# A change to a kernel

A Trainium2 kernel in Tile for eight cores. Each change is traced through the code before it is run; then its result is given, and at the end why.

## The inputs

From the reference program:

~~~python
D_MODEL = 1024
BATCH = 1
SEQ = 1024
DEPTH = 1
DA_HEADS = 4
DA_QK_DIM = 64
DA_V_DIM = 2 * DA_QK_DIM
DA_QK_WIDTH = DA_HEADS * 2 * DA_QK_DIM
DA_WIDTH = DA_HEADS * DA_V_DIM
DN_HEADS = 4
DN_K_DIM = 128
DN_V_DIM = 128
DN_WIDTH = DN_HEADS * DN_V_DIM
DN_QKV_WIDTH = DN_HEADS * (2 * DN_K_DIM + DN_V_DIM)
CONV_WIDTH = 4
CHUNK = 64
MIX_WIDTH = DA_WIDTH + DN_WIDTH
D_FF = 4 * D_MODEL
Q_BLOCK = 128
EPS = 1e-6
IN_WIDTH = 2 * DA_QK_WIDTH + DA_WIDTH + DN_QKV_WIDTH + DN_WIDTH + 2 * DN_HEADS
SPLIT_1 = DA_QK_WIDTH
SPLIT_2 = SPLIT_1 + DA_QK_WIDTH
SPLIT_3 = SPLIT_2 + DA_WIDTH
SPLIT_4 = SPLIT_3 + DN_QKV_WIDTH
SPLIT_5 = SPLIT_4 + DN_WIDTH
SPLIT_6 = SPLIT_5 + DN_HEADS
kernel_name = "hymba_diffattn_gdn_sqrelu"
_drawn_inputs = setup_float32
def setup_float32(seed: int = 0) -> dict:
    key = jax.random.key(0)
    ks = jax.random.split(key, 20)
    f32 = jnp.float32
    nrm = lambda k, shape, s: jax.random.normal(k, shape, f32) * s
    dt = jnp.exp(jax.random.uniform(ks[12], (DEPTH, DN_HEADS), f32, math.log(1e-3), math.log(1e-1)))
    return {
        "x": jax.random.normal(ks[0], (BATCH, SEQ, D_MODEL), f32),
        "norm1_w": 1.0 + nrm(ks[1], (DEPTH, D_MODEL), 0.02),
        "w_in": nrm(ks[2], (DEPTH, D_MODEL, IN_WIDTH), D_MODEL ** -0.5),
        "lambda_q1": nrm(ks[3], (DEPTH, DA_QK_DIM), 0.1),
        "lambda_k1": nrm(ks[4], (DEPTH, DA_QK_DIM), 0.1),
        "lambda_q2": nrm(ks[5], (DEPTH, DA_QK_DIM), 0.1),
        "lambda_k2": nrm(ks[6], (DEPTH, DA_QK_DIM), 0.1),
        "q_norm_w": 1.0 + nrm(ks[7], (DEPTH, DA_QK_DIM), 0.02),
        "k_norm_w": 1.0 + nrm(ks[8], (DEPTH, DA_QK_DIM), 0.02),
        "da_out_norm_w": 1.0 + nrm(ks[9], (DEPTH, DA_V_DIM), 0.02),
        "conv_w": nrm(ks[10], (DEPTH, CONV_WIDTH, DN_QKV_WIDTH), CONV_WIDTH ** -0.5),
        "A_log": jnp.log(jax.random.uniform(ks[11], (DEPTH, DN_HEADS), f32, 1.0, 16.0)),
        "dt_bias": dt + jnp.log(-jnp.expm1(-dt)),
        "dn_out_norm_w": 1.0 + nrm(ks[13], (DEPTH, DN_V_DIM), 0.02),
        "w_out": nrm(ks[14], (DEPTH, MIX_WIDTH, D_MODEL), MIX_WIDTH ** -0.5),
        "norm2_w": 1.0 + nrm(ks[15], (DEPTH, D_MODEL), 0.02),
        "w_up": nrm(ks[16], (DEPTH, D_MODEL, D_FF), D_MODEL ** -0.5),
        "w_down": nrm(ks[17], (DEPTH, D_FF, D_MODEL), D_FF ** -0.5),
    }
def setup_float32(seed=0):
    import zlib
    import numpy as np
    out = dict(_drawn_inputs(seed))
    spreads = {}
    factors = {'lambda_q1': 4.156,
     'lambda_k1': 3.019,
     'lambda_q2': 8.0,
     'q_norm_w': 5.334,
     'k_norm_w': 5.876,
     'da_out_norm_w': 5.063,
     'dn_out_norm_w': 7.342,
     'norm2_w': 3.504}
    for name, (base, spread) in spreads.items():
        noise = np.random.default_rng([zlib.crc32(name.encode()), seed]).standard_normal(out[name].shape)
        drawn = base * np.exp(spread * noise) if base else spread * noise
        out[name] = __import__('jax').numpy.asarray(drawn.astype(out[name].dtype))
    for name, factor in factors.items():
        out[name] = (out[name] * factor).astype(out[name].dtype)
    return out
def setup_inputs():
    return {k: jnp.asarray(v).astype(jnp.bfloat16) for k, v in setup_float32(0).items()}
~~~

## The kernel

This version passes the check below. Parts that the changes do not touch are left out, as marked.

~~~python
import numpy as np
import ml_dtypes
from concourse import mybir
import concourse.bass as bass
BF = mybir.dt.bfloat16
F32 = mybir.dt.float32
F16 = mybir.dt.float16
A = mybir.AluOpType
AF = mybir.ActivationFunctionType
X = mybir.AxisListType.X
EPS = 1e-6
NEG = -1e30
# ... lines 13 to 15 left out
def _consts():
    p = np.arange(128)[:, None]
    f = np.arange(128)[None, :]
    h = {"ident": (p == f)}
    h["m1"] = -((f == p + 1) & (p % 2 == 0)).astype(np.float32)
# ... lines 21 to 23 left out
    b = {"ident": (p == f)}
    b["mnq"] = np.where(f >= p, 0.0, NEG)
    b["causal"] = np.where(f <= p, 0.0, NEG)
# ... lines 27 to 30 left out
    cf = np.concatenate([(p <= f), np.ones((128, 128))], 1).astype(np.float32)
    return list(h), cat(h).astype(np.float16), list(b), cat(b).astype(ml_dtypes.bfloat16), cf
def kernel(tc, ins, outs):
    nc = tc.nc
    V, S, G, T = nc.vector, nc.scalar, nc.gpsimd, nc.tensor
    pid = nc.partition_id()
    off = pid * 128 + (pid // 4) * 1024
    hd = pid % 4
    x = ins["x"][0]
    win = ins["w_in"][0]
    out = outs[0][0]
    groups = [list(range(8))]
    hn, ch_np, bn, cb_np, cf_np = _consts()
    with tc.sbuf_pool(name="main", bufs=1) as sb:
# ... lines 45 to 47 left out
        pre_cm = tc.sbuf_pool(name="pre", bufs=1)
        mid = mid_cm.__enter__()
        pre = pre_cm.__enter__()
        xo = mid.tile([128, 1024], BF, name="xo")
        nc.sync.dma_start(out=xo[:], in_=x[bass.ds(pid * 128, 128), :])
        chh = mid.tile([128, ch_np.shape[1]], F16, name="chh")
        cht = nc.inline_tensor(ch_np, name="cht")
        cb = mid.tile([128, cb_np.shape[1]], BF, name="cb")
        cbt = nc.inline_tensor(cb_np, name="cbt")
        cf = mid.tile([128, 256], F32, name="cf")
        pa = sb.tile([20, 128], BF, name="pa")
        pb = sb.tile([12, 128], BF, name="pb")
        wab = sb.tile([128, 8, 8], BF, name="wab")
        adt = sb.tile([128, 2, 4], BF, name="adt")
        lamv = pre.tile([128, 4, 64], BF, name="lamv")
        w = pre.tile([128, 8, 3, 128], BF, name="w")
        S.dma_start(out=pa[0:8, :], in_=ins["norm1_w"][0].rearrange("(k p) -> k p", p=128))
        S.dma_start(out=wab[:], in_=win[:, 3584:3592].rearrange("(k p) c -> p k c", p=128))
        S.dma_start(out=adt[:, 0, :], in_=ins["A_log"][0:1, :].to_broadcast([128, 4]))
        S.dma_start(out=adt[:, 1, :], in_=ins["dt_bias"][0:1, :].to_broadcast([128, 4]))
        nc.sync.dma_start(out=cb[:, 0:128], in_=cbt[:, 0:128])
# ... lines 69 to 79 stand in the diff
        for c in range(2):
            nc.sync.dma_start(out=pb[10:11, c * 64:(c + 1) * 64], in_=ins["q_norm_w"][0:1, :])
            nc.sync.dma_start(out=pb[11:12, c * 64:(c + 1) * 64], in_=ins["k_norm_w"][0:1, :])
        for i, n in enumerate(("lambda_q1", "lambda_k1", "lambda_q2", "lambda_k2")):
            nc.sync.dma_start(out=lamv[:, i, :], in_=ins[n][0:1, :].to_broadcast([128, 64]))
        H = {n: chh[:, i * 128:(i + 1) * 128] for i, n in enumerate(hn)}
        C = {n: cb[:, i * 128:(i + 1) * 128] for i, n in enumerate(bn)}
        ident, identB = H["ident"], C["ident"]
        triF, onesF = cf[:, 0:128], cf[:, 128:256]
        levels = (2, 4, 8, 16, 32, 64)
        D2 = pre.tile([128, 1024], F16, name="D2")
        E2 = pre.tile([128, 1024], F16, name="E2")
        br = pre.tile([128, 1024], F16, name="br")
        sca = pre.tile([128, 4, 8], F32, name="sca")
        gp = pre.tile([128, 2, 8], BF, name="gp")
        ng = pre.tile([128, 3, 8], F32, name="ng")
# ... lines 96 to 101 stand in the diff
        gown = sb.tile([128, 8], F32, name="gown")
        gall = pre.tile([128, 8, 8], F32, name="gall")
        snd = sb.tile([128, 8, 128], BF, name="snd")
        rcv = sb.tile([128, 8, 128], BF, name="rcv")
        par = sb.tile([128, 20], F32, name="par")
        prb = sb.tile([128, 12], F32, name="prb")
        n1, n2, onw, qkw = par[:, 0:8], prb[:, 0:8], prb[:, 8:10], prb[:, 10:12]
        epsc = sb.tile([128, 2], F32, name="epsc")
        V.memset(epsc[:, 0:1], EPS)
        V.memset(epsc[:, 1:2], 1.0)
        P = pre.tile([128, 3, 1027], F16, name="P")
# ... lines 113 to 116 left out
        S.preload_act_table_set("natural_log_exp_and_others")
        with tc.sbuf_pool(name="fr", bufs=1) as wk, tc.psum_pool(name="frp", bufs=1) as ps:
            w16 = wk.tile([128, 8, 384], F16, name="w16")
            wrm = wk.tile([128, 512], BF, name="wrm")
            V.memset(wrm[:], 0.0)
            wps = ps.tile([128, 512], F32, name="wps", tag="pp", bufs=6)
# ... lines 123 to 128 left out
            S.activation(jk[:], xo[:], AF.Square, accum_out=ss[:])
            S.activation(ss[:], ss[:], AF.Ln, bias=epsc[:, 0:1], scale=1.0 / 1024)
            S.activation(ss[:], ss[:], AF.Exp, scale=-0.5)
            pap = ps.tile([128, 20], F32, name="pap", tag="tiny", bufs=1)
# ... lines 133 to 135 left out
            V.tensor_tensor(wab2[:], wab[:], n1.unsqueeze(2).to_broadcast([128, 8, 8]), A.mult)
            xs_ = wk.tile([128, 1024], F16, name="xs_")
            V.tensor_scalar(xs_[:], xo[:], ss[:], None, A.mult)
            tp = ps.tile([128, 8, 128], F16, name="tp", tag="xtp", bufs=1)
            for k in range(8):
                T.transpose(tp[:, k, :], xs_[:, k * 128:(k + 1) * 128], ident)
            for q in range(4):
                if q % 2 == 0:
                    V.tensor_copy(mine[:, 2 * q:2 * q + 2, :], tp[:, 2 * q:2 * q + 2, :])
                else:
                    S.copy(mine[:, 2 * q:2 * q + 2, :], tp[:, 2 * q:2 * q + 2, :])
            ab = ps.tile([128, 8], F32, name="ab", tag="tiny", bufs=1)
# ... lines 148 to 155 stand in the diff
            sp = wk.tile([128, 8], F32, name="sp")
            V.scalar_tensor_tensor(sp[:], xs[:], -1.0, xs[:], A.mult, A.min)
            S.activation(sp[:], sp[:], AF.Exp)
            S.activation(sp[:], sp[:], AF.Ln, bias=epsc[:, 1:2])
            eA = wk.tile([128, 4], F32, name="eA")
# ... lines 161 to 168 stand in the diff
                    incs.append(cc.remote_dma_broadcast_einops(
# ... lines 170 to 181 stand in the diff
                nc.sync.dma_start(out=wo[:, 4 * e:4 * e + 4, :], in_=ins["w_out"][0][512 * e:512 * e + 512, :].rearrange("(k p) c -> p k c", p=128))
            for e in range(NWU):
                nc.sync.dma_start(out=wu[:, :, 512 * e:512 * e + 512], in_=ins["w_up"][0][:, 512 * e:512 * e + 512].rearrange("(k p) c -> p k c", p=128))
# ... lines 185 to 192 stand in the diff
                pp[c] = ps.tile([128, 512], F32, name="pp", tag="pp", bufs=6)
            def pmm(q, js):
                for (j, hf) in js:
# ... lines 196 to 203 stand in the diff
            V.tensor_copy(sp1[:], gall[:, :, bass.ds(hd + 4, 1)])
            V.tensor_copy(gp[:, 0, :], g[:])
            V.tensor_tensor(gp[:, 1, :], g[:], gp[:, 0, :], A.subtract)
            V.tensor_tensor(g[:], gp[:, 0, :], gp[:, 1, :], A.add)
            S.activation(sca[:, 0, :], sp1[:], AF.Exp, scale=-1.0)
            V.tensor_copy(b16[:], sca[:, 0, :])
            cum = ps.tile([128, 2, 8], F32, name="cum", tag="tiny", bufs=1)
            T.matmul(cum[:, 0, :], triF, g[:], start=True, stop=True)
            T.matmul(cum[:, 1, :], onesF, g[:], start=True, stop=True)
            gc = wk.tile([128, 2, 8], F32, name="gc")
            V.tensor_copy(gc[:], cum[:])
            V.tensor_scalar(ng[:, 0, :], gc[:, 0, :], -1.0, None, A.mult)
# ... lines 216 to 221 stand in the diff
            T.matmul(pbp[:], pb[:], identB[0:12, 0:12], start=True, stop=True)
            V.tensor_copy(prb[:], pbp[:])
            for n, c in enumerate(jh):
                pmm(3, [c])
                j, hf = c
                dst = P[:, j, 3 + hf * 512:3 + (hf + 1) * 512]
                if n % 2 == 0:
                    S.copy(dst, pp[c][:])
                else:
                    V.tensor_copy(dst, pp[c][:])
        ms_cm.__exit__(None, None, None)
        ms_cm = tc.manual_schedule(engines={mybir.EngineType.Activation})
        ms_cm.__enter__()
# ... lines 235 to 241 stand in the diff
                qkf = wk.tile([128, 2], F32, name="qkf")
                qT = wk.tile([128, 1024], F16, name="qT")
                kT = wk.tile([128, 1024], F16, name="kT")
                vt = wk.tile([128, 8, 128], F16, name="vt")
                def qknorm(j, hf, dst):
                    hs = slice(hf * 512, (hf + 1) * 512)
                    Pj = P[:, j, 3 + hf * 512:515 + hf * 512]
                    sq = wk.tile([128, 512], BF, name="sq", tag="sq", bufs=2)
                    V.tensor_tensor(sq[:], Pj, Pj, A.mult)
                    sm = bank("sm")
                    T.matmul(sm[:], C["bones"], sq[:], start=True, stop=True)
                    rf = wk.tile([128, 512], F32, name="rf", tag="rf", bufs=2)
                    S.activation(rf[:], sm[:], AF.Ln, bias=epsc[:, 0:1], scale=1.0 / 64)
                    S.activation(rf[:], rf[:], AF.Exp, scale=-0.5)
                    def fin_():
# ... lines 257 to 263 stand in the diff
                    V.tensor_copy(vt[:, 4 * hf:4 * hf + 4, :], pv[:])
                V.tensor_scalar(qkf[:, 0:1], qkw[:, 0:1], 0.125, None, A.mult)
                V.tensor_copy(qkf[:, 1:2], qkw[:, 1:2])
                f1 = qknorm(1, 0, kT)
                f2 = qknorm(1, 1, kT)
                f1()
                f3 = qknorm(0, 1, qT)
                f2()
                vtrans(0)
                f3()
                vtrans(1)
                for i in range(2):
                    V.tensor_tensor(lt[:, i, :], lamv[:, 2 * i, :], lamv[:, 2 * i + 1, :], A.mult)
                V.tensor_reduce(ls[:], lt[:], X, A.add)
                S.activation(ls[:], ls[:], AF.Exp)
                V.memset(sgn[:, 0:1], 1.0)
                V.tensor_tensor(sgn[:, 1:2], ls[:, 1:2], ls[:, 0:1], A.subtract)
                V.tensor_scalar(sgn[:, 1:2], sgn[:, 1:2], -0.2, None, A.add)
                def scores(i):
                    sl = slice(i * 128, (i + 1) * 128)
                    n = (i + 1) * 128
# ... lines 285 to 301 stand in the diff
                    V.reciprocal(li[:], li[:])
# ... lines 303 to 309 stand in the diff
                        ap_ = bank("ap_")
# ... lines 311 to 320 stand in the diff
                    for j in range(i + 1):
                        T.matmul(o, aT[:, j * 128:(j + 1) * 128], vt[:, j, :], start=(j == 0), stop=(j == i))
                    os_ = wk.tile([128, 128], F32, name="os_", tag="os", bufs=2)
                    om = wk.tile([128, 1], F32, name="om", tag="om", bufs=2)
                    S.activation(os_[:], o, AF.Square, accum_out=om[:])
                    S.activation(om[:], om[:], AF.Ln, bias=epsc[:, 0:1], scale=1.0 / 128)
                    S.activation(om[:], om[:], AF.Exp, scale=-0.5)
                    V.tensor_scalar(snd[:, i, :], o, om[:], None, A.mult)
                order = [7, 6, 5, 4, 3, 2, 1, 0]
                sv = {}
                av = {}
                for t in range(10):
                    if t < 8:
                        sv[t] = scores(order[t])
                    if t == 0:
                        qknorm(0, 0, qT)()
# ... lines 337 to 340 left out
        with cond.Else():
            with tc.sbuf_pool(name="dn", bufs=1) as wk, tc.psum_pool(name="dnp", bufs=1) as ps:
                def bank(name, dt=F32, w_=512):
                    return ps.tile([128, w_], dt, name=name, tag="bk", bufs=7)
                def bc4(ap):
                    return ap.unsqueeze(1).to_broadcast([128, 4, 128])
                def v4(ap):
                    return ap.rearrange("p (a b) -> p a b", a=4)
                def pick(ap, s, hi):
                    return ap.rearrange("p (a t s) -> p a t s", t=2, s=s)[:, :, hi, :]
                S.preload_act_table_set("exp_and_others")
                mhalf = wk.tile([128, 1], F32, name="mhalf")
                V.memset(mhalf[:], -0.5)
                hat = wk.tile([128, 3, 1024], F16, name="hat")
                qh, kh, vh = hat[:, 0, :], hat[:, 1, :], hat[:, 2, :]
                qn = wk.tile([128, 1024], F16, name="qn")
                kn = wk.tile([128, 1024], F16, name="kn")
                kb = wk.tile([128, 1024], F16, name="kb")
                uw = wk.tile([128, 8, 256], F16, name="uw")
                QKT = wk.tile([128, 8, 128], F16, name="QKT")
# ... lines 361 to 366 stand in the diff
                        T.matmul(cp[:], cwd[:, 4 * j + t, :], P[:, j, hf * 512 + t:hf * 512 + t + 512], start=(t == 0), stop=(t == 3))
                    th = wk.tile([128, 512], F32, name="th", tag="th", bufs=2)
                    S.activation(th[:], cp[:], AF.Tanh)
                    V.scalar_tensor_tensor(hat[:, j, hf * 512:(hf + 1) * 512], th[:], 1.0, cp[:], A.add, A.mult)
                def decay(b):
                    R2 = bank("R2")
                    for i in range(4):
                        for q in range(2):
# ... lines 375 to 396 stand in the diff
                    rs = wk.tile([128, 4], F32, name="rs", tag="rs", bufs=2)
                    V.tensor_scalar(rs[:], s2[:], EPS, 1.0 if j == 1 else 128.0, A.add, A.mult)
                    rr = wk.tile([128, 4], F16, name="rr", tag="rr", bufs=4)
                    G.tensor_tensor(rr[:], rs[:], mhalf[:].to_broadcast([128, 4]), A.pow)
                    return rr
                def nrm2(b, j, rr):
                    bs = slice(b * 512, (b + 1) * 512)
                    nb = bank("nb")
                    for i in range(4):
                        T.matmul(nb[:, i * 128:(i + 1) * 128], rr[:, i:i + 1].to_broadcast([128, 128]), ident, start=True, stop=True)
                    V.tensor_tensor((kn if j == 1 else qn)[:, bs], hat[:, j, bs], nb[:], A.mult)
                    if j == 1:
                        V.tensor_tensor(kb[:, bs], kn[:, bs], br[:, bs], A.mult)
                st_ = {}
                ls_ = [slice(i * 128, (i + 1) * 128) for i in range(4)]
                css = [[slice((4 * b + i) * 128, (4 * b + i + 1) * 128) for i in range(4)] for b in range(2)]
                def build_k(b):
                    bs = slice(b * 512, (b + 1) * 512)
                    KK = bank("KK")
                    for i in range(4):
# ... lines 417 to 434 stand in the diff
                def build_q(b):
                    qg = st_[b][4]
                    bs = slice(b * 512, (b + 1) * 512)
                    QK = bank("QK")
                    for i in range(4):
# ... lines 440 to 462 stand in the diff
                    Xp = bank("Xp", w_=256)
                    for i in range(4):
                        T.matmul(Xp[:, i * 64:(i + 1) * 64], Ls[s][:, ls_[i]], pick(tm[:, ls_[i]], s, 0), start=True, stop=True)
                    S.copy(pick(xf, s, 0), Xp[:].rearrange("p (a s) -> p a s", s=s))
                def lev_t(b, s):
                    Ls, tt, tm, rhs, qg = st_[b]
                    xf = Xf[s][:, b, :]
                    if s < 64:
                        Tm = bank("Tm", w_=256)
                        for i in range(4):
                            T.matmul(Tm[:, i * 64:(i + 1) * 64], tt[:, ls_[i]], pick(xf[:, ls_[i]], s, 0), start=True, stop=True)
                    Tn = bank("Tn", w_=256)
                    for i in range(4):
                        T.matmul(Tn[:, i * 64:(i + 1) * 64], xf[:, ls_[i]], pick(tt[:, ls_[i]], s, 1), start=True, stop=True)
                    if s < 64:
                        lo = pick(tm[:], s, 0)
                        V.tensor_tensor(lo, Tm[:].rearrange("p (a s) -> p a s", s=s), lo, A.add)
                    up = pick(tt[:], s, 1)
                    V.tensor_tensor(up, Tn[:].rearrange("p (a s) -> p a s", s=s), up, A.add)
                def solve(b):
                    Ls, tt, tm, rhs, qg = st_[b]
                    ch = [4 * b + i for i in range(4)]
                    ls_ = [slice(i * 128, (i + 1) * 128) for i in range(4)]
                    for hp in range(2):
                        up = bank("up")
                        for q in range(2):
                            i = 2 * hp + q
                            T.matmul(up[:, q * 256:(q + 1) * 256], tt[:, ls_[i]], rhs[:, i, :], start=True, stop=True)
                        dst = uw[:, 4 * b + 2 * hp:4 * b + 2 * hp + 2, :].rearrange("p a b -> p (a b)")
                        if hp == 0:
                            S.copy(dst, up[:])
                        else:
# ... lines 495 to 507 stand in the diff
                    sp_[n] = bank("sp_", w_=128)
                    T.matmul(sp_[n][:], kdec[:, n, :], uw[:, n, 0:128], start=True, stop=(n == 0), skip_group_check=True)
                def scan_s(n):
                    st = state[0]
                    if n > 0:
                        T.matmul(sp_[n][:], AT[:, n, :], st[:], start=False, stop=True, skip_group_check=True)
                    new = wk.tile([128, 128], F16, name="st", tag="st", bufs=9)
                    V.tensor_copy(new[:], sp_[n][:])
                    state[0] = new
                    return st
                def outp(n, st):
                    op = bank("op", w_=128)
                    T.matmul(op[:], QKT[:, n, :], uw[:, n, 0:128], start=True, stop=(n == 0))
                    if n > 0:
                        T.matmul(op[:], Qe[:, n, :], st[:], start=False, stop=True)
                    os_ = wk.tile([128, 128], F32, name="os_", tag="os", bufs=2)
                    om = wk.tile([128, 1], F32, name="om", tag="om", bufs=4)
                    S.activation(os_[:], op[:], AF.Square, accum_out=om[:])
                    S.activation(om[:], om[:], AF.Ln, bias=epsc[:, 0:1], scale=1.0 / 128)
                    S.activation(om[:], om[:], AF.Exp, scale=-0.5)
                    def fin_():
                        V.tensor_scalar(snd[:, n, :], op[:], om[:], None, A.mult)
                    return fin_
# ... lines 531 to 585 stand in the diff
                scan_u(1)
                st0 = scan_s(0)
                st1 = scan_s(1)
                o0 = outp(0, st0)
                scan_u(2)
                st2 = scan_s(2)
                solve(1)
                o0()
                o1 = outp(1, st1)
# ... lines 595 to 623 left out
        G.tensor_copy(wu2[0:1, 0, 0:2], rcv[0:1, 0, 0:2])
# ... lines 625 to 630 left out
        with tc.sbuf_pool(name="tl", bufs=1) as wk, tc.psum_pool(name="tlp", bufs=1) as ps:
            zp = ps.tile([128, 512], F32, name="zp", tag="bk", bufs=4)
            for k in range(8):
                T.matmul(zp[:], xob[:, k, :], wz[:, k, :], start=(k == 0), stop=(k == 7))
            wp = ps.tile([128, 512], F32, name="wp", tag="bk", bufs=4)
# ... lines 636 to 640 left out
            V.tensor_tensor(mx[:], rcv[:, 4:8, :], sz[:], A.mult)
            onf = wk.tile([128, 2], F32, name="onf")
            V.tensor_scalar(onf[:, 0:1], onw[:, 0:1], 0.8, None, A.mult)
            V.tensor_copy(onf[:, 1:2], onw[:, 1:2])
            mT = wk.tile([128, 8, 128], BF, name="mT")
            for hf in range(2):
                mp = ps.tile([128, 4, 128], BF, name="mp", tag="tp", bufs=2)
                for i in range(4):
                    T.transpose(mp[:, i, :], (rcv[:, i, :] if hf == 0 else mx[:, i, :]), C["ident"])
                V.tensor_scalar(mT[:, 4 * hf:4 * hf + 4, :], mp[:], onf[:, hf:hf + 1], None, A.mult)
# ... lines 651 to 655 left out
            for hf in range(2):
                hs = slice(hf * 512, (hf + 1) * 512)
                yp = ps.tile([128, 512], F32, name="yp", tag="bk", bufs=4)
                for k in range(8):
                    T.matmul(yp[:], mT[:, k, :], wo[:, k, hs], start=(k == 0), stop=(k == 7))
                V.tensor_tensor(x1[:, hs], yp[:], xo[:, hs], A.add)
                S.copy(x1b[:, hs], x1[:, hs])
                S.activation(u[:, 0:4, :].rearrange("p a b -> p (a b)"), x1[:, hs], AF.Square, accum_out=ssx[:, hf:hf + 1])
                hp = ps.tile([128, 4, 128], BF, name="hp", tag="tp", bufs=2)
                for i in range(4):
                    T.transpose(hp[:, i, :], x1b[:, hf * 512 + i * 128:hf * 512 + (i + 1) * 128], C["ident"])
                V.tensor_tensor(h2[:, 4 * hf:4 * hf + 4, :], hp[:], n2[:, 4 * hf:4 * hf + 4].unsqueeze(2).to_broadcast([128, 4, 128]), A.mult)
            r2s = wk.tile([128, 1], F32, name="r2s")
            V.tensor_tensor(r2s[:], ssx[:, 0:1], ssx[:, 1:2], A.add)
            V.tensor_scalar(r2s[:], r2s[:], 1.0 / 1024, EPS, A.mult, A.add)
            V.reciprocal(r2s[:], r2s[:])
            for m in range(8):
                upp = ps.tile([128, 4, 128], F32, name="upp", tag="bk", bufs=4)
# ... lines 674 to 679 left out
                V.tensor_tensor(u[:, 4 * m:4 * m + 4, :], rl[:], rl[:], A.mult)
            fin = wk.tile([128, 4, 256], BF, name="fin")
            allo = wk.tile([128, 4, 8, 256], BF, name="allo")
            for c in range(4):
                dp = ps.tile([128, 256], F32, name="dp", tag="dp", bufs=2)
                for k in range(32):
                    T.matmul(dp[:], u[:, k, :], wd[:, k, 256 * c:256 * c + 256], start=(k == 0), stop=(k == 31))
                V.scalar_tensor_tensor(fin[:, c, :], dp[:], r2s[:], x1[:, 256 * c:256 * c + 256], A.mult, A.add)
# ... lines 688 to 695 left out
~~~

## The check

Each version is built for the chip and then run in the instruction-level simulator with its race detector on. The run must end, and the outputs must be finite and agree with the reference within bounds. A version can fail by a data race, a semaphore race, a deadlock, NaN or inf, wrong values, a read of memory that it has not written, or a refusal by the build. The simulator fills memory that was never written with NaN and refuses most reads of bytes that still belong to an earlier tile. Tile gives a tile its slot at its first write; tiles of one tag take their slots in the order in which the code first writes them, while other ready work may be reordered; a deadlock over slots is found when the kernel is built.

## Change 1, to the kernel above

~~~diff
--- before.py
+++ after.py
@@ -69,11 +69,8 @@
         nc.sync.dma_start(out=chh[:, 0:128], in_=cht[:, 0:128])
         for j in range(3):
             nc.sync.dma_start(out=pa[8 + 4 * j:12 + 4 * j, :], in_=ins["conv_w"][0][:, bass.ds(hd * 128 + j * 512, 128)])
-        for j in (1, 0, 2):
+        for j in (1, 0):
             nc.sync.dma_start(out=w[:, :, j, :], in_=win[:, bass.ds(off + j * 512, 128)].rearrange("(k p) c -> p k c", p=128))
-        nc.sync.dma_start(out=cf[:], in_=nc.inline_tensor(cf_np, name="cft")[:, :])
-        nc.sync.dma_start(out=cb[:, 128:], in_=cbt[:, 128:])
-        nc.sync.dma_start(out=chh[:, 128:], in_=cht[:, 128:])
         nc.sync.dma_start(out=pb[0:8, :], in_=ins["norm2_w"][0].rearrange("(k p) -> k p", p=128))
         nc.sync.dma_start(out=pb[8:9, :], in_=ins["da_out_norm_w"][0:1, :])
         nc.sync.dma_start(out=pb[9:10, :], in_=ins["dn_out_norm_w"][0:1, :])
@@ -96,6 +93,7 @@
         b16 = pre.tile([128, 8], F16, name="b16")
         cwd = pre.tile([128, 12, 128], F16, name="cwd")
         Xf = {s: pre.tile([128, 2, 512], F16, name="Xf%d" % s) for s in levels}
+        Ls_ = {s: pre.tile([128, 2, 512], F16, name="Ls%d" % s) for s in levels}
         xob = mid.tile([128, 8, 128], BF, name="xob")
         mine = mid.tile([128, 8, 128], F16, name="mine")
         xq = [pre.tile([128, 8, 2, 128], F16, name="xq%d" % q) for q in range(4)]
@@ -148,8 +146,9 @@
             for k in range(8):
                 T.matmul(ab[:], mine[:, k, :], wab2[:, k, :], start=(k == 0), stop=(k == 7))
             warm(8)
-            V.tensor_scalar(w16[:, 0, :], w[:, 0].rearrange("p a b -> p (a b)"), n1[:, 0:1], None, A.mult)
-            V.tensor_scalar(w16[:, 1, :], w[:, 1].rearrange("p a b -> p (a b)"), n1[:, 1:2], None, A.mult)
+            wf = w[:].rearrange("p k a b -> p k (a b)")
+            def fold(k, c0, c1):
+                V.tensor_scalar(w16[:, k, c0:c1], wf[:, k, c0:c1], n1[:, k:k + 1], None, A.mult)
             xs = wk.tile([128, 8], F32, name="xs")
             V.tensor_tensor(xs[:, 0:4], ab[:, 0:4], adt[:, 1, :], A.add)
             V.tensor_scalar(xs[:, 4:8], ab[:, 4:8], -1.0, None, A.mult)
@@ -161,8 +160,11 @@
             S.activation(eA[:], adt[:, 0, :], AF.Exp)
             V.scalar_tensor_tensor(gown[:], xs[:], 0.0, sp[:], A.max, A.add)
             V.scalar_tensor_tensor(gown[:, 0:4], gown[:, 0:4], -1.0, eA[:], A.mult, A.mult)
-            for k in range(2, 8):
-                V.tensor_scalar(w16[:, k, :], w[:, k].rearrange("p a b -> p (a b)"), n1[:, k:k + 1], None, A.mult)
+            for k in range(8):
+                fold(k, 0, 256)
+            for s in levels:
+                V.memset(Xf[s][:], 0.0)
+                V.memset(Ls_[s][:], 0.0)
             with tc.collective(replica_groups=groups, shared_outs=[t[:] for t in xq] + [gall[:]], sems=5) as cc:
                 incs = []
                 for q in range(4):
@@ -170,12 +172,18 @@
                         xq[q][:].rearrange("p r k f -> p r (k f)"), mine[:, 2 * q:2 * q + 2, :].rearrange("p k f -> p (k f)"),
                         remote_sem=cc.sems[q], repeat="R p f -> S p R f"))
                     if q == 1:
+                        G.dma_start(out=w[:, :, 2, :], in_=win[:, bass.ds(off + 1024, 128)].rearrange("(k p) c -> p k c", p=128))
                         incg = cc.remote_dma_broadcast_einops(gall[:], gown[:], remote_sem=cc.sems[4], repeat="R p f -> S p R f")
+                G.dma_start(out=cf[:], in_=nc.inline_tensor(cf_np, name="cft")[:, :])
+                G.dma_start(out=cb[:, 128:], in_=cbt[:, 128:])
+                G.dma_start(out=chh[:, 128:], in_=cht[:, 128:])
                 cc.wait_inc(cc.sems[0], incs[0], acquire=[xq[0][:]])
                 cc.wait_inc(cc.sems[1], incs[1], acquire=[xq[1][:]])
                 cc.wait_inc(cc.sems[4], incg, acquire=[gall[:]])
                 cc.wait_inc(cc.sems[2], incs[2], acquire=[xq[2][:]])
                 cc.wait_inc(cc.sems[3], incs[3], acquire=[xq[3][:]])
+            for k in range(8):
+                fold(k, 256, 384)
             G.tensor_copy(wz[0:1, 0, 0:2], xq[3][0:1, 0, 0, 0:2])
             nc.sync.dma_start(out=wz[:], in_=win[:, 3072:3584].rearrange("(k p) c -> p k c", p=128))
             for e in range(2):
@@ -185,8 +193,6 @@
             for t in range(12):
                 G.tensor_scalar(cwd[:, t, :], ident, par[:, 8 + t:9 + t], 0.5, A.mult, A.mult)
             G.tensor_tensor(xob[:], mine[:], n1.unsqueeze(2).to_broadcast([128, 8, 128]), A.mult)
-            for s in levels:
-                G.memset(Xf[s][:], 0.0)
             jh = [(1, 0), (1, 1), (0, 0), (0, 1), (2, 0), (2, 1)]
             pp = {jh[0]: wps}
             for c in jh[1:]:
@@ -196,8 +202,10 @@
                     for k in range(2):
                         T.matmul(pp[j, hf][:], w16[:, 2 * q + k, j * 128:(j + 1) * 128], xq[q][:, 4 * hf:4 * hf + 4, k, :],
                                  start=(q == 0 and k == 0), stop=(q == 3 and k == 1))
-            pmm(0, jh)
-            pmm(1, jh)
+            pmm(0, jh[:4])
+            pmm(1, jh[:4])
+            pmm(0, jh[4:])
+            pmm(1, jh[4:])
             g = wk.tile([128, 8], F32, name="g")
             sp1 = wk.tile([128, 8], F32, name="sp1")
             V.tensor_copy(g[:], gall[:, :, bass.ds(hd, 1)])
@@ -216,6 +224,7 @@
             V.tensor_tensor(ng[:, 1, :], gc[:, 0, :], sp1[:], A.subtract)
             V.tensor_tensor(ng[:, 2, :], gc[:, 1, :], gc[:, 0, :], A.subtract)
             S.activation(sca[:, 1:3, :], ng[:, 1:3, :], AF.Exp)
+            V.tensor_scalar(sca[:, 1, :], sca[:, 1, :], -1.0, None, A.mult)
             S.activation(sca[:, 3, :], gc[:, 1, :], AF.Exp)
             pmm(2, jh)
             pbp = ps.tile([128, 12], F32, name="pbp", tag="tiny", bufs=1)
@@ -235,7 +244,7 @@
         with tc.If(pid < 4) as cond:
             with tc.sbuf_pool(name="at", bufs=1) as wk, tc.psum_pool(name="atp", bufs=1) as ps:
                 def bank(name, dt=F32, w_=512):
-                    return ps.tile([128, w_], dt, name=name, tag="bk", bufs=4)
+                    return ps.tile([128, w_], dt, name=name, tag="bk", bufs=2)
                 lt = wk.tile([128, 2, 64], F32, name="lt")
                 ls = wk.tile([128, 2], F32, name="ls")
                 sgn = wk.tile([128, 2], F32, name="sgn")
@@ -257,7 +266,7 @@
                         V.scalar_tensor_tensor(dst[:, hs], Pj, qkf[:, j:j + 1], rf[:], A.mult, A.mult)
                     return fin_
                 def vtrans(hf):
-                    pv = ps.tile([128, 4, 128], F16, name="pv", tag="bk", bufs=4)
+                    pv = ps.tile([128, 4, 128], F16, name="pv", tag="bk", bufs=2)
                     for q in range(4):
                         i = 4 * hf + q
                         T.transpose(pv[:, q, :], P[:, 2, 3 + i * 128:131 + i * 128], ident)
@@ -285,17 +294,16 @@
                     nm = wk.tile([128, 2], F32, name="nm", tag="nm", bufs=3)
                     li = wk.tile([128, 2], F32, name="li", tag="li", bufs=3)
                     pr = wk.tile([128, 2, 1024], F16, name="pr", tag="pr", bufs=3)
+                    sc = [ps.tile([128, 1024], F32, name="sc", tag="sc", bufs=3) for c in range(2)]
+                    for b in range(0, n, 512):
+                        e = min(n, b + 512)
+                        for c in range(2):
+                            cs = slice(c * 64, (c + 1) * 64)
+                            T.matmul(sc[c][:, b:e], qT[cs, sl], kT[cs, b:e], start=True, stop=e < n)
                     for c in range(2):
-                        cs = slice(c * 64, (c + 1) * 64)
-                        sc = ps.tile([128, 1024], F32, name="sc", tag="sc", bufs=2)
-                        for b in range(0, n, 512):
-                            e = min(n, b + 512)
-                            last = e == n
-                            T.matmul(sc[:, b:e], qT[cs, sl], kT[cs, b:e], start=True, stop=not last)
-                            if last:
-                                T.matmul(sc[:, n - 128:n], C["ident"], C["causal"], start=False, stop=True)
-                        V.tensor_reduce(nm[:, c:c + 1], sc[:, 0:n], X, A.max, negate=True)
-                        S.activation(pr[:, c, 0:n], sc[:, 0:n], AF.Exp, bias=nm[:, c:c + 1], accum_out=li[:, c:c + 1])
+                        T.matmul(sc[c][:, n - 128:n], C["ident"], C["causal"], start=False, stop=True)
+                        V.tensor_reduce(nm[:, c:c + 1], sc[c][:, 0:n], X, A.max, negate=True)
+                        S.activation(pr[:, c, 0:n], sc[c][:, 0:n], AF.Exp, bias=nm[:, c:c + 1], accum_out=li[:, c:c + 1])
                     return li, pr
                 def combine(i, li, pr):
                     n = (i + 1) * 128
@@ -303,7 +311,7 @@
                     V.tensor_tensor(li[:], li[:], sgn[:], A.mult)
                     dg = wk.tile([128, 2, 128], F16, name="dg", tag="dg", bufs=2)
                     for c in range(2):
-                        V.tensor_scalar(dg[:, c, :], ident, li[:, c:c + 1], None, A.mult)
+                        G.tensor_scalar(dg[:, c, :], ident, li[:, c:c + 1], None, A.mult)
                     aT = wk.tile([128, 1024], F16, name="aT", tag="aT", bufs=3)
                     for b in range(0, n, 512):
                         e = min(n, b + 512)
@@ -311,10 +319,7 @@
                         for j in range(b, e, 128):
                             for c in range(2):
                                 T.matmul(ap_[:, j - b:j - b + 128], pr[:, c, j:j + 128], dg[:, c, :], start=(c == 0), stop=(c == 1))
-                        if b == 0:
-                            V.tensor_copy(aT[:, b:e], ap_[:, 0:e - b])
-                        else:
-                            S.copy(aT[:, b:e], ap_[:, 0:e - b])
+                        S.copy(aT[:, b:e], ap_[:, 0:e - b])
                     return aT
                 def outp(i, aT):
                     o = bank("o")[:, 0:128]
@@ -361,6 +366,7 @@
                 AT = wk.tile([128, 8, 128], F16, name="AT")
                 Qe = wk.tile([128, 8, 128], F16, name="Qe")
                 kdec = wk.tile([128, 8, 128], F16, name="kdec")
+                dgl = wk.tile([128, 8, 128], F16, name="dgl")
                 def conv(hf, j):
                     cp = bank("cp")
                     for t in range(4):
@@ -375,22 +381,23 @@
                             T.matmul(R2[:, i * 128:(i + 1) * 128], gp[:, q, 4 * b + i:4 * b + i + 1].to_broadcast([128, 128]), C["tri"],
                                      start=(i == 0 and q == 0), stop=True, skip_group_check=True)
                     S.activation(E2[:, b * 512:(b + 1) * 512], R2[:], AF.Exp)
+                    for i in range(4):
+                        T.matmul(R2[:, i * 128:(i + 1) * 128], C["ident"], C["mnq"], start=False, stop=True, skip_group_check=True)
+                    for i in range(4):
+                        n = 4 * b + i
+                        S.activation(D2[:, n * 128:(n + 1) * 128], R2[:, i * 128:(i + 1) * 128], AF.Exp, bias=ng[:, 0, n:n + 1])
+                def betas(b):
                     B = bank("B")
                     for i in range(4):
                         T.matmul(B[:, i * 128:(i + 1) * 128], b16[:, 4 * b + i:4 * b + i + 1].to_broadcast([128, 128]), ident, start=True, stop=True)
-                    V.tensor_copy(br[:, b * 512:(b + 1) * 512], B[:])
-                    def fin_mm():
-                        for i in range(4):
-                            T.matmul(R2[:, i * 128:(i + 1) * 128], C["ident"], C["mnq"], start=False, stop=True, skip_group_check=True)
-                    def fin_act():
-                        for i in range(4):
-                            n = 4 * b + i
-                            S.activation(D2[:, n * 128:(n + 1) * 128], R2[:, i * 128:(i + 1) * 128], AF.Exp, bias=ng[:, 0, n:n + 1])
-                    return fin_mm, fin_act
+                    S.copy(br[:, b * 512:(b + 1) * 512], B[:])
                 def nrm1(b, j):
                     bs = slice(b * 512, (b + 1) * 512)
                     sq = wk.tile([128, 512], BF, name="sq", tag="sq", bufs=2)
-                    V.tensor_tensor(sq[:], hat[:, j, bs], hat[:, j, bs], A.mult)
+                    if j == 1:
+                        V.tensor_tensor(sq[:], hat[:, j, bs], hat[:, j, bs], A.mult)
+                    else:
+                        S.activation(sq[:], hat[:, j, bs], AF.Square)
                     s2 = ps.tile([128, 4], F32, name="s2", tag="tiny", bufs=1)
                     for i in range(4):
                         T.matmul(s2[:, i:i + 1], sq[:, i * 128:(i + 1) * 128], C["ones"][:, 0:1], start=True, stop=True)
@@ -417,18 +424,22 @@
                         T.matmul(KK[:, ls_[i]], kn[:, css[b][i]], kb[:, css[b][i]], start=True, stop=True)
                     LT = wk.tile([128, 512], F16, name="LT", tag="LT", bufs=2)
                     V.tensor_tensor(LT[:], KK[:], D2[:, bs], A.mult)
+                    L1 = wk.tile([128, 512], F16, name="L1", tag="L1", bufs=2)
+                    tt = wk.tile([128, 512], F16, name="tt", tag="tt", bufs=2)
+                    V.tensor_tensor(v4(L1[:]), v4(LT[:]), bc4(H["m1"]), A.mult)
+                    V.tensor_tensor(v4(tt[:]), v4(L1[:]), bc4(ident), A.add)
+                    t0 = bank("t0")
+                    for i in range(4):
+                        T.matmul(t0[:, ls_[i]], tt[:, ls_[i]], ident, start=True, stop=True)
+                    tm = wk.tile([128, 512], F16, name="tm", tag="tm", bufs=2)
+                    S.copy(tm[:], t0[:])
                     Ls = {}
-                    for s in (1,) + levels:
-                        Ls[s] = wk.tile([128, 512], F16, name="Ls%d" % s, tag="Ls%d" % s, bufs=2)
-                        (V if s <= 4 else G).tensor_tensor(v4(Ls[s][:]), v4(LT[:]), bc4(H["m%d" % s]), A.mult)
-                        if s == 1:
-                            tt = wk.tile([128, 512], F16, name="tt", tag="tt", bufs=2)
-                            V.tensor_tensor(v4(tt[:]), v4(Ls[1][:]), bc4(ident), A.add)
-                            t0 = bank("t0")
-                            for i in range(4):
-                                T.matmul(t0[:, ls_[i]], tt[:, ls_[i]], ident, start=True, stop=True)
-                            tm = wk.tile([128, 512], F16, name="tm", tag="tm", bufs=2)
-                            S.copy(tm[:], t0[:])
+                    for s in levels:
+                        Ls[s] = Ls_[s][:, b, :]
+                        m = H["m%d" % s]
+                        hv = lambda ap: ap.rearrange("p (a u t s) -> p a u t s", a=4, t=2, s=s)[:, :, :, 1, :]
+                        mv = pick(m, s, 1).unsqueeze(1).to_broadcast([128, 4, 64 // s, s])
+                        (V if s <= 4 else G).tensor_tensor(hv(Ls[s]), hv(LT[:]), mv, A.mult)
                     rhs = wk.tile([128, 4, 256], F16, name="rhs", tag="rhs", bufs=2)
                     qg = wk.tile([128, 512], F16, name="qg", tag="qg", bufs=2)
                     st_[b] = (Ls, tt, tm, rhs, qg)
@@ -440,23 +451,25 @@
                         T.matmul(QK[:, ls_[i]], kn[:, css[b][i]], qn[:, css[b][i]], start=True, stop=True)
                     V.tensor_tensor(QKT[:, 4 * b:4 * b + 4, :].rearrange("p a b -> p (a b)"), QK[:], D2[:, bs], A.mult)
                     G.tensor_tensor(qg[:], qn[:, bs], E2[:, bs], A.mult)
+                def sc4(q, b):
+                    return sca[:, q, 4 * b:4 * b + 4].unsqueeze(2).to_broadcast([128, 4, 128])
                 def build_tk(b):
                     rhs = st_[b][3]
-                    tk = bank("tk", F16)
-                    for i in range(4):
-                        T.transpose(tk[:, ls_[i]], kn[:, css[b][i]], ident)
-                    for i in range(4):
-                        n = 4 * b + i
-                        S.activation(rhs[:, i, 128:256], tk[:, ls_[i]], AF.Copy, scale=sca[:, 1, n:n + 1])
-                        V.tensor_scalar(kdec[:, n, :], tk[:, ls_[i]], sca[:, 2, n:n + 1], None, A.mult)
+                    tk = ps.tile([128, 4, 128], F16, name="tk", tag="bk", bufs=7)
+                    for i in range(4):
+                        T.transpose(tk[:, i, :], kn[:, css[b][i]], ident)
+                    tks = wk.tile([128, 4, 128], F16, name="tks", tag="tks", bufs=2)
+                    S.copy(tks[:], tk[:])
+                    G.tensor_tensor(rhs[:, :, 128:256], tks[:], sc4(1, b), A.mult)
+                    G.tensor_tensor(kdec[:, 4 * b:4 * b + 4, :], tks[:], sc4(2, b), A.mult)
                 def build_tv(b):
                     rhs = st_[b][3]
-                    tv = bank("tv", F16)
-                    for i in range(4):
-                        T.transpose(tv[:, ls_[i]], vh[:, css[b][i]], ident)
-                    for i in range(4):
-                        n = 4 * b + i
-                        S.activation(rhs[:, i, 0:128], tv[:, ls_[i]], AF.Copy, scale=sca[:, 0, n:n + 1])
+                    tv = ps.tile([128, 4, 128], F16, name="tv", tag="bk", bufs=7)
+                    for i in range(4):
+                        T.transpose(tv[:, i, :], vh[:, css[b][i]], ident)
+                    tvs = wk.tile([128, 4, 128], F16, name="tvs", tag="tks", bufs=2)
+                    S.copy(tvs[:], tv[:])
+                    G.tensor_tensor(rhs[:, :, 0:128], tvs[:], sc4(0, b), A.mult)
                 def lev_x(b, s):
                     Ls, tt, tm, rhs, qg = st_[b]
                     xf = Xf[s][:, b, :]
@@ -495,13 +508,14 @@
                             V.tensor_copy(dst, up[:])
                     Ap = bank("Ap")
                     for i, n in enumerate(ch):
-                        T.matmul(Ap[:, ls_[i]], uw[:, n, 128:256], kdec[:, n, :], start=True, stop=True)
-                    for i, n in enumerate(ch):
-                        V.scalar_tensor_tensor(AT[:, n, :], ident, sca[:, 3, n:n + 1], Ap[:, ls_[i]], A.mult, A.subtract)
+                        T.matmul(Ap[:, ls_[i]], uw[:, n, 128:256], kdec[:, n, :], start=True, stop=False)
+                        T.matmul(Ap[:, ls_[i]], ident, dgl[:, n, :], start=False, stop=True)
+                    S.copy(AT[:, 4 * b:4 * b + 4, :].rearrange("p a b -> p (a b)"), Ap[:])
                     Qp = bank("Qp")
                     for i, n in enumerate(ch):
-                        T.matmul(Qp[:, ls_[i]], uw[:, n, 128:256], QKT[:, n, :], start=True, stop=True)
-                    V.tensor_tensor(Qe[:, 4 * b:4 * b + 4, :].rearrange("p a b -> p (a b)"), qg[:], Qp[:], A.subtract)
+                        T.matmul(Qp[:, ls_[i]], uw[:, n, 128:256], QKT[:, n, :], start=True, stop=False)
+                        T.matmul(Qp[:, ls_[i]], ident, qg[:, ls_[i]], start=False, stop=True)
+                    V.tensor_copy(Qe[:, 4 * b:4 * b + 4, :].rearrange("p a b -> p (a b)"), Qp[:])
                 state = [None]
                 sp_ = {}
                 def scan_u(n):
@@ -531,55 +545,55 @@
                 conv(0, 1)
                 conv(1, 1)
                 rk0 = nrm1(0, 1)
-                d0mm, d0act = decay(0)
+                decay(0)
+                betas(0)
                 rk1 = nrm1(1, 1)
-                conv(0, 0)
+                conv(0, 2)
                 nrm2(0, 1, rk0)
-                d0mm()
-                d0act()
-                d1mm, d1act = decay(1)
+                betas(1)
+                build_k(0)
+                decay(1)
                 nrm2(1, 1, rk1)
-                build_k(0)
-                d1mm()
-                d1act()
-                conv(1, 0)
+                lev_x(0, 2)
                 build_k(1)
-                lev_x(0, 2)
-                rq0 = nrm1(0, 0)
                 lev_t(0, 2)
                 lev_x(1, 2)
-                rq1 = nrm1(1, 0)
+                conv(1, 2)
                 lev_x(0, 4)
                 lev_t(1, 2)
-                conv(0, 2)
+                conv(0, 0)
                 lev_t(0, 4)
                 lev_x(1, 4)
-                nrm2(0, 0, rq0)
+                conv(1, 0)
+                S.preload_act_table_set("natural_log_exp_and_others")
                 lev_x(0, 8)
                 lev_t(1, 4)
-                conv(1, 2)
-                S.preload_act_table_set("natural_log_exp_and_others")
+                build_tk(0)
+                rq0 = nrm1(0, 0)
                 lev_t(0, 8)
                 lev_x(1, 8)
-                nrm2(1, 0, rq1)
+                build_tv(0)
+                rq1 = nrm1(1, 0)
                 lev_x(0, 16)
                 lev_t(1, 8)
-                build_tk(0)
+                for n in range(8):
+                    V.tensor_scalar(dgl[:, n, :], ident, sca[:, 3, n:n + 1], None, A.mult)
+                nrm2(0, 0, rq0)
+                build_tk(1)
                 lev_t(0, 16)
                 lev_x(1, 16)
-                build_tv(0)
+                nrm2(1, 0, rq1)
+                build_q(0)
                 lev_x(0, 32)
                 lev_t(1, 16)
-                build_q(0)
+                build_tv(1)
                 lev_t(0, 32)
                 lev_x(1, 32)
-                build_tk(1)
+                build_q(1)
                 lev_x(0, 64)
                 lev_t(1, 32)
-                build_tv(1)
                 lev_t(0, 64)
                 lev_x(1, 64)
-                build_q(1)
                 solve(0)
                 lev_t(1, 64)
                 scan_u(0)
~~~

### Trace

1. Hunks in order.
- Loads: `w` j=2, `cf`, `cb[:, 128:]`, `chh[:, 128:]` leave the sync queue.
- New `Ls_`, six tiles [128, 2, 512] F16 in `pre`.
- `fold(k, c0, c1)` fills `w16` by column ranges; `Xf` and `Ls_` are zeroed on Vector.
- The four loads reappear as `G.dma_start` inside `tc.collective`; `fold(k, 256, 384)` follows it.
- `G.memset(Xf)` goes; `pmm(0/1)` is split into `jh[:4]`, `jh[4:]`.
- `sca[:, 1, :]` is negated.
- Attention: tag `bk` 4 to 2, `sc` 2 to 3, matmuls of both halves interleaved, `dg` on GpSimd, `aT` copies all on Scalar.
- DeltaNet: `dgl`, `betas`, merged `decay`, q squares on Scalar, half-width `Ls` writes, `tks`/`tvs`, `solve` sums in PSUM, a new call order.

2. Does `w16` get all its columns? `wf` is [128, 8, 384], so j=0,1 are columns 0:256 and j=2 is 256:384. `fold(0..7, 0, 256)` then `fold(0..7, 256, 384)` cover 384 per k. `pmm(0, jh[:4])` reads j 1 and 0 only; `pmm(0, jh[4:])` reads j=2 after the second fold. Each bank still sees q=0,k=0 as start and q=3,k=1 as stop. The six `pp` tiles are first written in the order jh[0..5] (jh[0] is `wps`, earlier). Accumulation holds.

3. Who writes `w[:, :, 2, :]`, `cf`, `cb[:, 128:]`, `chh[:, 128:]` before their readers? The G DMAs stand before `fold(k, 256, 384)`, `triF` in `cum`, `C["tri"]`, `C["bones"]`, `H["m%d"]`. The early reads printed use `ident` and `identB`, columns 0:128, still on sync. `fold(k, 0, 256)` touches disjoint bytes of `w`. These are plain same-dtype copies into SBUF, legal from GpSimd; run lengths are 256 bytes in `w`. `off + 1024` equals `off + j*512` at j=2. One open point: the DMAs sit inside the `tc.collective` body beside `cc.wait_inc`; how that body treats an ordinary tracked DMA is not printed. Nothing in the five `cc.sems` is handed to these DMAs, so the counts of sems 0 to 4 are unaltered. That leaves a residual doubt, not a fault.

4. Can the moved work form a cycle there? The G queue issues broadcasts, DMAs, then waits; the broadcasts need `mine` and `gown`, both produced before. The Vector memsets need nothing from G. Peers send regardless of the new loads. No cycle.

5. Are half-width `Ls` writes complete? For s=2, `hv` gives [128, 4, 32, 2], and `mv` is `pick(m, 2, 1)` = [128, 32, 2] broadcast to the same. For s=16: [128, 4, 4, 16]; for s=64: [128, 4, 1, 64]. The unwritten t=0 columns hold zero from `V.memset(Ls_[s][:], 0.0)`. Were mask entries there zero? `m1` has f = p+1 with p even, an odd f, and `lev_x` stores its product in low columns of rows named by Ls columns, so the coupling is upper f, low p. Lines 21 to 23, which make the other masks, are left out; the algebra of `lev_t` (upper columns only of `tt` updated) agrees. Batch b has its own half `Ls_[s][:, b, :]`, so there is no reuse. `Ls[1]` is no longer in the dict, and levels start at 2, so no reader misses it.

6. Sign check. `rhs[:, :, 128:256]` uses `sc4(1, b)`, now negative, so `uw[:, n, 128:256]` flips. Ap becomes minus its old value plus `ident.T @ dgl` = diag(sca3): old `ident*sca3 - Ap`. Qp becomes minus old plus `qg`: old `qg - Qp`. `scan_u` and `outp` use `uw[:, n, 0:128]` only, scaled by sca 0, unflipped. The printed uses of sca 1 are consistent.

7. Does interleaving groups in one bank lose sums? In `Ap`, i=0 runs start then add into columns 0:128, then i=1 starts. The Trainium skill's PSUM page says `first_mm` clears bits over the whole bank and keeps data; each earlier group is already closed, so nothing is lost. In `decay`, only i=0,q=0 starts; the `mnq` additions come after E2's read of R2, ordered by Tile's tracking of the same tile, and bits remain set.

8. Attention banks: 2×1 + 3×2 = 8. Scores for i=7, n=1024: b=0 writes sc[0], sc[1]; b=512 the same with stop False; then causal lands on 896:1024 in each. The c=0 and c=1 matmuls occupy row groups 0:64 and 64:128; the TensorE tiling rule forbids different row tiles in one bank together, and here each c has its own tile of two banks. For i=0, n=128: one block, then causal.

9. Slot order for `sc`: scores(7) takes 0,1; scores(6) takes slot 2, then needs slot 0, freed by the c=0 Exp of scores(7), which needs only its own tile. `bk` with 2: `sm` is freed by Ln, `pv` by its copy, each `ap_` by the Scalar copy right after, `o` by the final tensor_scalar. In program order at most one is live, so the manual Scalar order, with every `aT` copy on it, does not wait on something later. `pr` stays at 3. No deadlock appears.

10. DeltaNet call order. `betas(0)` precedes `nrm2(0,1)`; `betas(1)` precedes `nrm2(1,1)`; `decay(0)` precedes `build_k(0)`; `decay(1)` and `nrm2(1,1)` precede `build_k(1)`. conv(·,2) precedes `build_tv`; conv(·,0) precedes `nrm1(·,0)`; `nrm2(0,0)` precedes `build_q(0)`, `nrm2(1,0)` precedes `build_q(1)`; both tk, tv, q precede their `solve`. The last Tanh, conv(1,0), is before the table switch; later Scalar work is Square, Copy, Ln, Exp. `dgl` is written for n=0..7 before `solve(0)`.

11. Engine legality. GpSimd reads `tks`, `LT`, `li`, `sca`, all SBUF; PSUM is read by Scalar or Vector only. `tk`/`tv` are 1 KiB in one bank and F16 like their input; tags stay 7+1 banks. `tks` with 2 buffers is released by its G products. New dtype mixes (F32 scale, F16 data) are computed in fp32.

12. Space: `pre` grows 6×2 KiB = 12 KiB; `dn` drops 14 KiB of `Ls` tags and gains `L1` 2, `dgl` 2, `tks` 2, a net of +4 KiB with `dn` open and +12 KiB with `at` or `fr`, whose printed tiles are far smaller than `dn`'s. The total cannot be formed, since `NWU` and the weight tiles are partly left out.

13. Weighing: no certain fault was found. The riskiest new access is the `G.dma_start` into `w[:, :, 2, :]` inside the collective, closed by `fold(k, 256, 384)` reading it as a tracked tile after the block. Remaining doubts are that body's handling and the peak space. The forecast is a pass.

Verdict before the run: it passes the check (chance of passing: 71 in 100).

### Result

The version passed the check.

## Why change 1 passed

A near version read memory that it had not written, or went out of bounds:

~~~text
concourse.bass_interp.WorkerFailure: Worker process crashed during simulation: 1 (exit code 1), 2 (exit code 1), 3 (exit code 1), 4 (exit code 1), 5 (exit code 1), 7 (exit code 1), 8 (exit code 1)
Worker 1 raised RuntimeError: Attempt to read data for sbuf tensor w_122 (id: 15) accessed memory that's uninitialized
(The other workers' errors are in this exception's `raised`, and on stderr.)
~~~

From that version to this one:

~~~diff
--- before.py
+++ after.py
@@ -163,6 +163,4 @@
             for k in range(8):
                 fold(k, 0, 256)
-            for k in range(8):
-                fold(k, 256, 384)
             for s in levels:
                 V.memset(Xf[s][:], 0.0)
@@ -185,4 +183,6 @@
                 cc.wait_inc(cc.sems[2], incs[2], acquire=[xq[2][:]])
                 cc.wait_inc(cc.sems[3], incs[3], acquire=[xq[3][:]])
+            for k in range(8):
+                fold(k, 256, 384)
             G.tensor_copy(wz[0:1, 0, 0:2], xq[3][0:1, 0, 0, 0:2])
             nc.sync.dma_start(out=wz[:], in_=win[:, 3072:3584].rearrange("(k p) c -> p k c", p=128))
~~~

The change takes the load of `w[:, :, 2, :]` off the sync queue and reissues it on GpSimd inside the collective, under `if q == 1`. The place that could break is the order in the code between that load and the first read of its bytes. In the passing version the readers `fold(k, 256, 384)`, columns 256:384 of `wf` being j=2, stand after the `tc.collective` block, so the load is already traced as the writer and Tile makes each fold wait for it.

The near version differs only in where that loop stands: directly after `fold(k, 0, 256)`, before the collective. There the reads are traced first. No earlier line writes those bytes, so no dependency on the load exists, and the load is instead a later writer. The run ended with "sbuf tensor w_122 ... accessed memory that's uninitialized". The message names the tensor, not the instruction; the moved loop is the only difference, and the version with it moved back passes, so it is the reader.

The deciding rule, that a dependency follows the order in which the code issues accesses, comes from the language's access-history tracking and is confirmed by the two runs. `pmm(0, jh[4:])`, the first reader of `w16` columns 256:384, also stands after the second fold.

On a chip. No chip run of this version is shown, and a pass in the simulator leaves that open.

The trace in hindsight. The forecast was right. Step 3 decided it, naming the load and `fold(k, 256, 384)` after it; step 13 chose the same access as riskiest. False in step 4: the G queue does not issue "then waits". By default `cc.wait_inc` executes nothing and holds no engine; it declares that a semaphore will gain a count, and this core's later accesses to the buffers in `acquire=` wait for it. The finding of no cycle stands. Step 9's "In program order at most one is live" holds for the printed `bk` tiles: `fin_` does not use `sm`, and each `ap_` is copied out before the next `bank` call. Step 12 calls the space total unformable because of left-out lines, and step 5 leans on left-out mask lines. Step 3's doubt about an ordinary load inside the collective body, and step 12's about space, are settled by the pass for the build and simulator.

To carry over. When a load is moved later in a Tile kernel, check that every reader of exactly those bytes, including a slice of a loop that once read the whole tile, still stands after the load in the code.
